# A change to a kernel

A Trainium2 kernel in raw Bass. Each change is traced through the code before it is run; then its result is given, and at the end why.

## The inputs

From the reference program:

~~~python
D_MODEL = 1024
BATCH = 1
SEQ = 1024
DEPTH = 2
DEC_BATCH = 8
DEC_SEQ = 1
PAST_LEN = 2048
PAGE_SIZE = 128
N_MIXERS = 2
HEAD_DIM = 64
RWKV_HEADS = D_MODEL // HEAD_DIM
DECAY_LORA = 64
AAA_LORA = 64
GATE_LORA = 128
N_MIX_VEC = 6
ATT_HEADS = D_MODEL // HEAD_DIM
KV_HEADS = 4
GROUP = ATT_HEADS // KV_HEADS
WINDOW = 128
ATT_BLOCK = 128
ROPE_DIM = HEAD_DIM // 4
ROPE_THETA = 500000.0
D_FF = 4 * D_MODEL
N_RWKV = (DEPTH + N_MIXERS - 1) // N_MIXERS
N_ATTN = DEPTH // N_MIXERS
NORM_EPS = 1e-6
LNX_EPS = 64e-5
N_ADA = 6
kernel_name = 'rwkv7_swa_sink_hybrid_decode_step'
~~~

The reference program's inputs, by name, type and shape:

~~~text
x_prompt: float32 [1, 1024, 1024]
x_sample: float32 [8, 1, 1024]
c_prompt: float32 [1, 1024]
c_sample: float32 [8, 1024]
state_wkv: float32 [1, 8, 16, 64, 64]
state_shift: float32 [1, 8, 1024]
cache_k: float32 [1, 8, 128, 4, 64]
cache_v: float32 [1, 8, 128, 4, 64]
norm1_g: float32 [2, 1024]
norm2_g: float32 [2, 1024]
ada_w: float32 [2, 1024, 6144]
ada_b: float32 [2, 6144]
mlp_up: float32 [2, 1024, 4096]
mlp_down: float32 [2, 4096, 1024]
final_g: float32 [1024]
rw_mix: float32 [1, 6, 1024]
rw_wr: float32 [1, 1024, 1024]
rw_wk: float32 [1, 1024, 1024]
rw_wv: float32 [1, 1024, 1024]
rw_wo: float32 [1, 1024, 1024]
rw_w0: float32 [1, 1024]
rw_w1: float32 [1, 1024, 64]
rw_w2: float32 [1, 64, 1024]
rw_a0: float32 [1, 1024]
rw_a1: float32 [1, 1024, 64]
rw_a2: float32 [1, 64, 1024]
rw_g1: float32 [1, 1024, 128]
rw_g2: float32 [1, 128, 1024]
rw_kk: float32 [1, 1024]
rw_ka: float32 [1, 1024]
rw_rk: float32 [1, 16, 64]
rw_lnx_g: float32 [1, 1024]
rw_lnx_b: float32 [1, 1024]
at_wqkv: float32 [1, 1024, 1536]
at_bqkv: float32 [1, 1536]
at_wo: float32 [1, 1024, 1024]
at_sink: float32 [1, 16]
~~~

## The kernel

This version passes the check below. Parts that the changes do not touch are left out, as marked.

~~~python
from contextlib import ExitStack, contextmanager
import numpy as np
import concourse.bass as bass
from concourse import mybir
F32 = mybir.dt.float32
F32R = mybir.dt.float32r
ALU = mybir.AluOpType
ACT = mybir.ActivationFunctionType
AX = mybir.AxisListType.X
D = 1024
DB = D // 128
SEQ = 1024
DEC = 8
NV = 1 + DEC
# ... lines 15 to 17 left out
HD = 64
HEADS = D // HD
C = 64
NCH = SEQ // C
# ... lines 22 to 77 left out
    def __init__(self, eng, sem, per=0, i=0, base=0):
        self.eng, self.sem, self.n = eng, sem, 0
# ... lines 80 to 85 left out
class Net:
    def semaphore(self, name):
# ... lines 88 to 91 left out
    net.sems = []
# ... lines 93 to 99 left out
def build(nc, io):
    with ExitStack() as root:
        net = Net()
        net.nc, net.io = nc, io
        def sb(name, shape, dt=F32):
            return root.enter_context(nc.sbuf_tensor(name, shape, dt))
        net.const = sb("const", [128, CONST_N])
        net.param = sb("param", [128, 3 * 128])
        net.mod = sb("mod", [128, 2 * N_ADA * DB, NV])
        net.gain = sb("gain", [128, 5, DB, NV])
        def scratch(name, shape):
            return nc.dram_tensor(name, shape, F32).ap()
        net.scratch = scratch
        net.x_saved = scratch("x_saved", [128, DB, TOK])
        net.hx_saved = scratch("hx_saved", [128, DB, 1 + TOK])
        net.sL, net.sLm, net.sA, net.sG, net.sRt, net.sAt, net.sBt, net.sKt, net.sBS, net.sBV = (
            scratch("scr_" + n, [DB, 128, TOK]) for n in ("L", "Lm", "A", "G", "Rt", "At", "Bt", "Kt", "BS", "BV"))
        net.sM = scratch("scr_M", [NCH, DB, 128, C])
        net.sT = scratch("scr_T", [NCH, DB, 128, C])
        net.sV = scratch("scr_V", [TOK, D])
        net.sY = scratch("scr_Y", [TOK, D])
        net.sSmp = scratch("scr_Smp", [6, DEC, D])
        with ExitStack() as rwkv:
            net.sprev = rwkv.enter_context(nc.sbuf_tensor("sprev", [128, DB, DEC], F32))
            net.pend = rwkv.enter_context(nc.sbuf_tensor("pend", [128, DB, NCH], F32))
# ... lines 125 to 149 left out
        net.X = sb("X", [128, DB, TOK])
# ... lines 151 to 179 left out
def operands(net, ctx, tag, with_weights=True):
    nc = net.nc
    net.HH = ctx.enter_context(nc.sbuf_tensor(f"{tag}_HH", [128, DB, TOK], F32R))
    net.HL = ctx.enter_context(nc.sbuf_tensor(f"{tag}_HL", [128, DB, TOK], F32R))
# ... lines 184 to 187 left out
    net.wraw = ctx.enter_context(nc.sbuf_tensor(f"{tag}_wraw", [128, 2, DB, 128], F32))
    net.wH = ctx.enter_context(nc.sbuf_tensor(f"{tag}_wH", [128, 2, DB, 128], F32R))
    net.wL = ctx.enter_context(nc.sbuf_tensor(f"{tag}_wL", [128, 2, DB, 128], F32R))
# ... lines 191 to 193 left out
def stage_start(net):
# ... lines 195 to 199 left out
    with ExitStack() as ctx:
        def sb(name, shape, dt=F32):
            return ctx.enter_context(nc.sbuf_tensor(name, shape, dt))
        def sem(name):
            return net.semaphore(name)
# ... lines 205 to 212 left out
        tp = [ctx.enter_context(nc.psum_tensor(f"tp{i}", [128, 4, 128], F32)) for i in range(2)]
# ... lines 214 to 221 left out
        s_dv = sem("s_dv")
        ident = c_(net, "ident")
# ... lines 224 to 227 left out
        def _(sp):
# ... lines 229 to 238 left out
            for l in range(2):
                with sp.Fori(0, per_layer) as g:
                    for k in range(8):
                        sp.wait_ge(s_acc, g + l * per_layer + 1)
                        sp.dma_start(ada_w[:, k, :], io["ada_w"][l, k * 128:(k + 1) * 128, bass.ds(g * GROUP, GROUP)]).then_inc(s_w[k], 16)
# ... lines 244 to 291 left out
        def _(dve):
# ... lines 293 to 316 left out
            with dve.Fori(0, groups) as g:
# ... lines 318 to 320 left out
                dve.tensor_tensor(
# ... lines 322 to 324 left out
                    ALU.add).then_inc(s_mod, 1)
            dve.wait_ge(s_mod, groups + 1)
            for n, (name, l, part) in enumerate([("norm1_g", 0, 1), ("norm2_g", 0, 4), ("norm1_g", 1, 1), ("norm2_g", 1, 4)]):
# ... lines 328 to 330 left out
                dve.scalar_tensor_tensor(out=net.gain[:, n], in0=scale, scalar=1.0, in1=g, op0=ALU.add, op1=ALU.mult).then_inc(s_dv, 1)
            at = PARAM_AT["final_g"]
            dve.tensor_copy(net.gain[:, 4], net.param[:, at:at + DB].unsqueeze(2).to_broadcast([128, DB, NV])).then_inc(s_dv, 1)
# ... lines 334 to 337 left out
class Norm:
    def __init__(self, net, ctx, tag, gain, shift, keep=None, split=True, sq=None, rs=None, ps=None):
        nc = net.nc
        self.net, self.gain, self.shift, self.keep, self.split = net, gain, shift, keep, split
        sem = lambda name: net.semaphore(f"{tag}_{name}")
# ... lines 343 to 348 left out
        self.s_smp, self.s_dv = sem("smp"), sem("dv")
# ... lines 350 to 357 left out
        net = self.net
# ... lines 359 to 375 left out
    def dve(self, dve):
        net = self.net
        dve.wait_ge(self.s_used, DB)
        dve.tensor_scalar(tiles(self.rs[:]), self.ps[:, :, 0:TT], 1.0 / D, EPS, ALU.mult, ALU.add).then_inc(self.s_mean, 1)
# ... lines 380 to 382 left out
        for b in range(DB):
# ... lines 384 to 395 left out
            dve.tensor_tensor(h[:, SEQ:TOK], h[:, SEQ:TOK], self.shift[:, b, 1:NV], ALU.add).then_inc(self.s_smp, 1)
# ... lines 397 to 401 left out
        net = self.net
# ... lines 403 to 407 left out
    def __init__(self, net, ctx, tag, cols=128):
        nc = net.nc
        self.net, self.cols = net, cols
        sem = lambda name: net.semaphore(f"{tag}_{name}")
# ... lines 412 to 419 left out
        net = self.net
# ... lines 421 to 428 left out
        net = self.net
# ... lines 430 to 447 left out
def add_gated(dve, net, pan, p, m, gate, tmp, s_free, s_tmp, n_before):
# ... lines 449 to 452 left out
        ins = dve.scalar_tensor_tensor(out=X[:, a:z], in0=pan.acc[:, n, 0:z - a], scalar=blk(gate, m)[:, 0:1], in1=X[:, a:z], op0=ALU.mult, op1=ALU.add)
# ... lines 454 to 457 left out
    dve.tensor_tensor(X[:, SEQ:TOK], X[:, SEQ:TOK], tmp, ALU.add).then_inc(s_free, 1)
def stage_mlp(net, layer):
# ... lines 460 to 463 left out
    with ExitStack() as ctx:
        def sb(name, shape, dt=F32):
            return ctx.enter_context(nc.sbuf_tensor(f"mlp{layer}_{name}", shape, dt))
        def sem(name):
            return net.semaphore(f"mlp{layer}_{name}")
# ... lines 469 to 537 left out
def stage_norm1_rwkv(net):
    nc, io = net.nc, net.io
    with ExitStack() as ctx:
        norm = Norm(net, ctx, "rn", net.gain[:, 0], mod_part(net, 0, 0), keep=net.hx[:, :, 1:1 + TOK], split=False)
        sem = lambda name: net.semaphore(f"rn_{name}")
        srow = ctx.enter_context(nc.sbuf_tensor("shift_rows", [DEC, D], F32))
        last = ctx.enter_context(nc.sbuf_tensor("last_rows", [NV, D], F32))
        tp = [ctx.enter_context(nc.psum_tensor(f"rn_tp{i}", [128, 4, 128], F32)) for i in range(2)]
        s_in, s_tp, s_prev, s_last, s_out, s_zero = sem("in"), sem("tp"), sem("prev"), sem("last"), sem("out"), sem("zero")
        ident = c_(net, "ident")
        block = ctx.enter_context(nc.Block())
        @block.sync
        def _(sp):
# ... lines 551 to 553 left out
            sp.dma_start(io["out_shift_prompt"].rearrange("a b d -> (a b) d"), last[0:1, :]).then_inc(s_out, 16)
            sp.dma_start(io["out_shift_sample"].rearrange("a b d -> (a b) d"), last[1:NV, :]).then_inc(s_out, 16)
# ... lines 556 to 558 left out
        def _(pe):
# ... lines 560 to 567 left out
            for n in range(2):
                pe.wait_ge(s_prev, n + 1)
                for q in range(4):
                    ins = pe.transpose(tp[n][0:NV, q, :], net.hx[:, 4 * n + q, SEQ:SEQ + NV], ident)
# ... lines 572 to 576 left out
        def _(dve):
            dve.memset(net.hx[:, :, 0:1], 0.0).then_inc(s_zero, 1)
# ... lines 579 to 582 left out
            for n in range(2):
                dve.wait_ge(s_tp, n + 3)
                dve.tensor_copy(last[:, n * 512:(n + 1) * 512].rearrange("v (q c) -> v q c", q=4), tp[n][0:NV, :, :]).then_inc(s_last, 2)
class Mix:
    def __init__(self, net, ctx, tag, which, s_hx=None):
        self.net, self.at, self.s_hx = net, PARAM_AT["rw_mix"] + 8 * which, s_hx
        sem = lambda name: net.semaphore(f"{tag}_{name}")
# ... lines 590 to 595 left out
    def dve(self, dve):
        net = self.net
# ... lines 598 to 600 left out
        for b in range(DB):
# ... lines 602 to 609 left out
            dve.scalar_tensor_tensor(out=d, in0=d, scalar=net.param[:, self.at + b:self.at + b + 1], in1=h, op0=ALU.mult, op1=ALU.add).then_inc(self.s_xm, 1)
# ... lines 611 to 613 left out
def stage_lora(net, which):
    nc, io = net.nc, net.io
    tag = f"lora_{which}"
    R = {"w": 64, "a": 64, "g": 128}[which]
# ... lines 618 to 620 left out
    with ExitStack() as ctx:
        def sb(name, shape, dt=F32):
            return ctx.enter_context(nc.sbuf_tensor(f"{tag}_{name}", shape, dt))
        def sem(name):
            return net.semaphore(f"{tag}_{name}")
# ... lines 626 to 634 left out
        s_out, s_dv, s_ready = sem("sig"), sem("dv"), sem("ready")
# ... lines 636 to 685 left out
        def _(dve):
# ... lines 687 to 690 left out
            if which == "w":
                chain = Chain(dve, s_dv)
                dve.wait_ge(s_w2, 32)
                for b in range(DB):
# ... lines 695 to 699 left out
                    chain.link(dve.tensor_tensor_scan(L, start[:], o, 0.0, ALU.mult, ALU.add))
                    dve.tensor_tensor(o, L, o, ALU.subtract).then_inc(s_ready, 1)
def stage_r(net):
    nc, io = net.nc, net.io
    with ExitStack() as ctx:
        def sb(name, shape, dt=F32):
            return ctx.enter_context(nc.sbuf_tensor(f"r_{name}", shape, dt))
        def sem(name):
            return net.semaphore(f"r_{name}")
# ... lines 709 to 743 left out
        def _(dve):
# ... lines 745 to 751 left out
            with dve.Fori(0, DB // 2) as j:
                for s in range(2):
                    dve.wait_ge(s_P, j * 2 + s + 1)
                    dve.wait_ge(s_st[s], j * 16 + 16)
                    for n in range(NT):
                        pan.summed(dve, j * 2 + s, n)
                        t = slice(n * TT, (n + 1) * TT)
# ... lines 759 to 762 left out
def stage_k(net):
    nc, io = net.nc, net.io
    with ExitStack() as ctx:
        def sb(name, shape, dt=F32):
            return ctx.enter_context(nc.sbuf_tensor(f"k_{name}", shape, dt))
        def sem(name):
            return net.semaphore(f"k_{name}")
# ... lines 770 to 778 left out
        M = sb("M", [128, NCH, C])
        pM = ctx.enter_context(nc.psum_tensor("k_pM", [128, NCH, C], F32))
        s_M, s_Mev, s_Mst = sem("M"), sem("Mev"), sem("Mst")
        ps = ctx.enter_context(nc.psum_tensor("k_ps", [128, NT, 512], F32))
        s_ld, s_st, s_bst = [sem("ld0"), sem("ld1")], [sem("st0"), sem("st1")], sem("bst")
        s_sq, s_exp, s_ln, s_inv, s_bsev = sem("sq"), sem("exp"), sem("ln"), sem("inv"), sem("bsev")
        s_m, s_out, s_bq, s_dv, s_ssr = sem("max"), sem("out"), sem("bonus"), sem("dv"), sem("ss_read")
# ... lines 786 to 790 left out
        def col(name, b):
            at = PARAM_AT[name]
            return net.param[:, bass.ds(b + at, 1)]
        @block.sync
        def _(sp):
            def body(b, s, i):
# ... lines 797 to 800 left out
                for buf, src in ((A, net.sA), (L, net.sL), (Lm, net.sLm), (Rt, net.sRt)):
                    sp.dma_start(buf[:, s, :], row(src, b)).then_inc(s_ld[s], 16)
            around(sp, body)
        @block.gpsimd
        def _(pool):
            with pool.Fori(0, DB // 2) as j:
                for s in range(2):
                    pan.split(pool, j * 2 + s, s, j)
        @block.tensor
        def _(pe):
            def bonus(b):
                pe.wait_ge(s_bq, b + 1)
                pe.wait_ge(s_ssr, b + 1)
# ... lines 814 to 822 stand in the diff
                        ins = pe.matmul(pM[r, c, :], A[r, s, t], Lm[r, s, t], start=True, stop=True, skip_group_check=True, tile_position=(64 * h, 64 * h))
                ins.then_inc(s_M, 1)
            def squares(b):
                pe.wait_ge(s_bsev, b + 1)
                for n in range(NT):
                    pe.wait_ge(s_sq, b * NT + n + 1)
                    ins = pe.matmul(ps[:, n, 0:TT], headsum, inv[:, n * TT:(n + 1) * TT], start=True, stop=True)
                ins.then_inc(s_ss, 1)
            def body(b, s, i):
# ... lines 832 to 841 stand in the diff
        def _(act):
            def bonus_out(b):
                act.wait_ge(s_bsum, b + 1)
                act.wait_ge(s_bst, b * 16 + 16)
                act.activation(tiles(bs[:]), ps[:, :, 0:TT], ACT.Copy).then_inc(s_bsev, 1)
                act.wait_ge(s_bsev, b + 2)
                act.dma_start(row(net.sBS, b), bs[:]).then_inc(s_bst, 16)
            def save_systems(b):
                act.wait_ge(s_Mev, b + 2)
                act.dma_start(net.sM[:, bass.ds(b, 1)].rearrange("c a p t -> p c (a t)"), M[:]).then_inc(s_Mst, 16)
            def body(b, s, i):
                first = isinstance(b, int) and b == 0
                for n in range(NT):
                    t = slice(n * TT, (n + 1) * TT)
# ... lines 856 to 862 left out
                for n in range(NT):
                    t = slice(n * TT, (n + 1) * TT)
                    act.activation(inv[:, t], k[:, t], ACT.Square, scale=col("rw_kk", b)).then_inc(s_sq, 1)
                act.wait_ge(s_ld[s], i * 64 + 64)
                act.activation(blk(net.pend, b), L[:, s, C - 1:SEQ:C], ACT.Exp).then_inc(s_exp, 1)
# ... lines 868 to 888 left out
        def _(dve):
# ... lines 890 to 901 left out
            dve.tensor_scalar(omka[:], ka, -1.0, 1.0, ALU.mult, ALU.add).then_inc(s_dv, 1)
            at = CONST_AT["lt"]
            lt = net.const[:, at:at + C].unsqueeze(1).to_broadcast([128, NCH, C])
# ... lines 905 to 908 left out
            def body(b, s, i):
# ... lines 910 to 914 left out
                dve.wait_ge(s_ld[s], i * 64 + 64)
                dve.wait_ge(s_st[1 - s], (i + s) * 48 + 48)
                ch.link(dve.tensor_scalar(am[:], a, col("rw_ka", b), omka[:, bass.ds(b, 1)], ALU.mult, ALU.add))
# ... lines 918 to 941 left out
def stage_v(net):
    nc, io = net.nc, net.io
    with ExitStack() as ctx:
        def sb(name, shape, dt=F32):
            return ctx.enter_context(nc.sbuf_tensor(f"v_{name}", shape, dt))
        def sem(name):
            return net.semaphore(f"v_{name}")
# ... lines 949 to 962 left out
        Z, tmp = sb("Z", [128, 2, C * C]), sb("tmp", [128, 2, 1024])
# ... lines 964 to 966 left out
        ident = c_(net, "ident")
        w = io["rw_wv"][0]
        half = NCH // 2
        systems = lambda t: t.rearrange("(g c) b (r s) t -> g (c b r) (s t)", g=2, r=2)
        block = ctx.enter_context(nc.Block())
        @block.sync
        def _(sp):
            for g in range(2):
                sp.dma_start(Z[:, g, :], systems(net.sM)[g]).then_inc(s_M, 16)
# ... lines 976 to 981 left out
            for g in range(2):
                sp.wait_ge(s_z, 4 * (C - 2) - 1 + g)
                sp.wait_ge(s_diag, 1)
                sp.dma_start(systems(net.sT)[g], Z[:, g, :]).then_inc(s_zst, 16)
# ... lines 986 to 999 left out
        def _(pe):
            def turn(b, s):
                pe.wait_ge(s_v, b * NT + NT)
                for h in range(2):
                    pe.wait_ge(s_tev, b * 3 + h + 1)
                    for q in range(4):
                        t = (4 * h + q) * 128
                        ins = pe.transpose(tb[h][:, q, :], v[:, s, t:t + 128], ident)
                    ins.then_inc(s_t, 1)
                pe.wait_ge(s_tev, b * 3 + 3)
                pe.transpose(tb[2][0:DEC, 0, :], v[:, s, SEQ:TOK], ident).then_inc(s_t, 1)
# ... lines 1011 to 1017 left out
        def _(act):
            def out(b):
# ... lines 1020 to 1026 left out
                cols = net.sV[:, bass.ds(b * 128, 128)]
# ... lines 1028 to 1033 left out
            def body(b, s, i):
# ... lines 1035 to 1037 left out
                for n in range(NT):
                    t = slice(n * TT, (n + 1) * TT)
# ... lines 1040 to 1057 left out
        def _(dve):
# ... lines 1059 to 1067 left out
            for s in range(1, C - 1):
                for g in range(2):
                    z = Z[:, g, :].rearrange("p (u t) -> p u t", t=C)
                    if n >= 2:
                        dve.wait_ge(s_z, n - 1)
                    shape = [128, s, C - 1 - s]
                    p = tmp[:, g, 0:s * (C - 1 - s)].rearrange("p (u t) -> p u t", u=s)
                    dve.tensor_tensor(p, z[:, 0:s, s:s + 1].to_broadcast(shape), z[:, s:s + 1, s + 1:C].to_broadcast(shape), ALU.mult).then_inc(s_z, 1)
                    n += 1
                for g in range(2):
                    z = Z[:, g, :].rearrange("p (u t) -> p u t", t=C)
                    shape = [128, s, C - 1 - s]
                    p = tmp[:, g, 0:s * (C - 1 - s)].rearrange("p (u t) -> p u t", u=s)
                    dve.wait_ge(s_z, n - 1)
                    dve.tensor_tensor(z[:, 0:s, s + 1:C], z[:, 0:s, s + 1:C], p, ALU.add).then_inc(s_z, 1)
                    n += 1
            dve.memset(Z[:, :, 0:C * C:C + 1], 1.0).then_inc(s_diag, 1)
def stage_samples(net):
    nc, io = net.nc, net.io
    with ExitStack() as ctx:
        def sb(name, shape, dt=F32):
            return ctx.enter_context(nc.sbuf_tensor(f"step_{name}", shape, dt))
        def sem(name):
            return net.semaphore(f"step_{name}")
# ... lines 1092 to 1094 left out
        S, tmp = sb("S", [128, HD, HD]), sb("tmp", [128, HD, HD])
        sa, y = sb("sa", [128, HD]), sb("y", [128, HD])
        tb = [ctx.enter_context(nc.psum_tensor(f"step_tb{i}", [128, 4, 128], F32)) for i in range(2)]
        s_in, s_S, s_t, s_tev, s_rows, s_vec, s_dv, s_out = sem("in"), sem("S"), sem("t"), sem("tev"), sem("rows"), sem("vec"), sem("dv"), sem("out")
        ident = c_(net, "ident")
        block = ctx.enter_context(nc.Block())
        @block.sync
        def _(sp):
            for i, src in enumerate((net.sAt, net.sRt, net.sBt, net.sKt)):
                sp.dma_start(cols[:, i], src[:, :, SEQ:TOK].rearrange("b p t -> p b t")).then_inc(s_in, 16)
            sp.dma_start(S[:], io["state_wkv"][0].rearrange("s h i j -> (s h) i j")).then_inc(s_S, 16)
# ... lines 1106 to 1112 left out
            sp.dma_start(io["out_wkv_sample"][0].rearrange("s h i j -> (s h) i j"), S[:]).then_inc(s_out, 16)
# ... lines 1114 to 1116 left out
        def _(pe):
            pe.wait_ge(s_in, 64)
            for n in range(10):
# ... lines 1120 to 1122 left out
                for q in range(4):
                    src = cols[:, i, 4 * h + q, :] if i < 4 else net.Ps[:, 4 * h + q, :]
                    ins = pe.transpose(tb[n % 2][0:DEC, q, :], src, ident)
# ... lines 1126 to 1132 left out
        def _(dve):
            ch = Chain(dve, s_dv)
            At, Rt, Bt, Kt, P, V = (vec[:, i, :] for i in range(6))
            shape = [128, HD, HD]
            along_j = lambda x: x.unsqueeze(1).to_broadcast(shape)
            along_i = lambda x: x.unsqueeze(2).to_broadcast(shape)
            dve.wait_ge(s_S, 16)
            dve.wait_ge(s_vec, 96)
            ch.link(dve.tensor_tensor(tmp[:], S[:], along_j(At), ALU.mult))
            ch.link(dve.tensor_reduce(sa[:], tmp[:], AX, ALU.add))
            ch.link(dve.tensor_tensor(tmp[:], along_i(sa[:]), along_j(Bt), ALU.mult))
            ch.link(dve.tensor_tensor(S[:], S[:], tmp[:], ALU.add))
            ch.link(dve.tensor_tensor(tmp[:], along_i(V), along_j(Kt), ALU.mult))
            ch.link(dve.tensor_tensor(S[:], S[:], tmp[:], ALU.add))
            ch.link(dve.tensor_tensor(tmp[:], S[:], along_j(Rt), ALU.mult))
            ch.link(dve.tensor_reduce(y[:], tmp[:], AX, ALU.add))
            ch.link(dve.tensor_tensor(S[:], S[:], along_j(P), ALU.mult))
            dve.sem_inc(s_dv, 3)
def stage_scan(net):
    nc, io = net.nc, net.io
    Q = DB // 2
    BODY = 4
    with ExitStack() as ctx:
        def sb(name, shape, dt=F32):
            return ctx.enter_context(nc.sbuf_tensor(f"c_{name}", shape, dt))
        def sem(name):
            return net.semaphore(f"c_{name}")
        ARI = sb("ARI", [128, 2, DB, 3, 2, C])
        BK = sb("BK", [128, 2, 2, 2, DB, 128])
        Z = sb("Z", [128, 2, 2, DB, C])
# ... lines 1163 to 1175 stand in the diff
        lt_at, le_at = CONST_AT["lt"], CONST_AT["le"]
        maskK = net.const[:, lt_at:lt_at + 192].unsqueeze(1).unsqueeze(1).to_broadcast([128, 2, 2, 192])
        maskB = net.const[:, le_at:le_at + 128].unsqueeze(1).to_broadcast([128, 4, 128])
        LOADS = 15
        Y0 = 3
        block = ctx.enter_context(nc.Block())
        def chunks(eng, work):
            with eng.Fori(0, NCH // BODY - 1) as i:
                for k in range(BODY):
                    work(i * BODY + k, k, i, False)
            for k in range(BODY):
                work(NCH - BODY + k, k, NCH // BODY - 1, k == BODY - 1)
        @block.sync
        def _(sp):
            sp.wait_ge(s_zero, 4)
            sp.wait_ge(s_zero2, 2)
            with sp.Fori(0, NCH // BODY) as i:
                for s in range(2):
                    two = i * 2 + s
                    sp.wait_ge(s_Y, two * 2 + 1)
                    t = bass.ds(two * 2 * C, 2 * C)
                    for n, src in enumerate((net.sAt, net.sRt)):
                        sp.dma_start(ARI[:, s, :, n].rearrange("p b c t -> p b (c t)"), src[:, :, t].rearrange("b p t -> p b t")).then_inc(s_ld[s], 16)
                    for n, src in enumerate((net.sBt, net.sKt)):
                        for h in range(2):
                            r = slice(64 * h, 64 * h + 64)
                            for c in range(2):
                                sp.dma_start(BK[r, s, c, n, :, r], src[:, r, bass.ds(two * 2 * C + c * C, C)].rearrange("b p t -> p b t")).then_inc(s_ld[s], 16)
                    for c in range(2):
                        rows = net.sV[bass.ds(two * 2 * C + c * C, C)].rearrange("t (b h d) -> h t b d", h=2, d=HD)
                        for h in range(2):
                            r = slice(64 * h, 64 * h + 64)
                            sp.dma_start(V[r, s, c, :, r], rows[h]).then_inc(s_ld[s], 16)
                    sp.dma_start(Z[:, s].rearrange("p c b t -> p (c b) t"), net.sT[bass.ds(two * 2, 2)].rearrange("c b p t -> p (c b) t")).then_inc(s_ld[s], 16)
        @block.gpsimd
# ... lines 1211 to 1216 stand in the diff
                h = b % 2
                return pe.matmul(out[64 * h:64 * h + 64, b // 2, :], lhsT, rhs, start=start, stop=stop, skip_group_check=True, tile_position=(0, 64 * h))
            def grams(c, k, i, half):
# ... lines 1220 to 1225 stand in the diff
                    pe.matmul(pB[:, q, :], BK[:, s, cc, 0, b, :], ARI[:, s, b, 1:3, cc, :], start=True, stop=True, skip_group_check=True)
                    ins = pe.matmul(pK[:, q // 2, (q % 2) * 192:(q % 2) * 192 + 192], BK[:, s, cc, 1, b, :], ARI[:, s, b, :, cc, :], start=True, stop=True, skip_group_check=True)
# ... lines 1228 to 1239 stand in the diff
                if not last:
                    grams(*ahead, 0)
                pe.wait_ge(s_Ua, c + 2)
                pe.wait_ge(s_Ud, c + 2)
                for b in range(DB):
                    ins = mm(pSA, b, Z[:, s, cc, b, :], U[:, b, :], b < 2, True)
                ins.then_inc(s_SA, 1)
# ... lines 1247 to 1265 stand in the diff
            pe.wait_ge(s_S, NCH + 1)
            for n in range(2):
                pe.wait_ge(s_Tev, n + 1)
                for q in range(4):
                    ins = pe.transpose(pT[:, q, :], S[:, 4 * n + q, :], ident)
                ins.then_inc(s_T, 1)
        def halves(h, out, src):
            for a in range(2):
                r = slice(64 * a, 64 * a + 64)
                yield out[r, h::2, r], src[64 * h:64 * h + 64, :, r]
        @block.scalar
        def _(act):
            def work(c, k, i, last):
                s = k % 2
                act.wait_ge(s_U, c + 1)
                for o, p in halves(0, U, pU):
                    ins = act.activation(o, p, ACT.Copy)
                ins.then_inc(s_Ua, 1)
                act.wait_ge(s_SA, c + 1)
                for o, p in halves(0, SA, pSA):
                    ins = act.activation(o, p, ACT.Copy)
                ins.then_inc(s_Sa, 1)
                act.wait_ge(s_Y, c + 1 + Y0)
                if k < 2:
                    act.wait_ge(s_yst[s], i * 64 + 32)
                else:
                    act.wait_ge(s_yst[s], i * 64 + 64)
                act.activation(Y[:, s], pY[:], ACT.Copy).then_inc(s_Yev, 1)
                act.wait_ge(s_Yev, c + 2)
                rows = net.sY[bass.ds(c * C, C)].rearrange("t (q h d) -> h t q d", h=2, d=128)
                for h in range(2):
                    act.dma_start(rows[h], Y[64 * h:64 * h + 64, s]).then_inc(s_yst[s], 16)
            chunks(act, work)
            for n in range(2):
                act.wait_ge(s_T, n + 1)
                act.activation(St[:, 4 * n:4 * n + 4, :], pT[:], ACT.Copy).then_inc(s_Tev, 1)
            act.wait_ge(s_Tev, 3)
            for h in range(2):
                r = slice(64 * h, 64 * h + 64)
                act.dma_start(io["out_wkv_prompt"][0, 0].rearrange("(b h) i j -> h i b j", h=2)[h], St[r, :, r]).then_inc(s_out, 16)
            for s in range(2):
                act.wait_ge(s_yst[s], NCH // 2 * 32 + 32)
            act.wait_ge(s_out, 32)
        @block.vector
# ... lines 1310 to 1326 stand in the diff
            def masked(c, g, half):
                dve.wait_ge(s_G, c * 2 + half + 1)
                b = slice(4 * half, 4 * half + 4)
                dve.tensor_tensor(G[:, g, b, 0:2].rearrange("p b i t -> p b (i t)"), pB[:], maskB, ALU.mult).then_inc(s_Gev, 1)
                dve.tensor_tensor(G[:, g, b, 2:5].rearrange("p (q b) i t -> p q b (i t)", q=2), pK[:, :, 0:384].rearrange("p q (b x) -> p q b x", b=2), maskK, ALU.mult).then_inc(s_Gev, 1)
            def work(c, k, i, last):
                g = k % 2
                dve.wait_ge(s_U, c + 1)
                for o, p in halves(1, U, pU):
                    ins = dve.tensor_copy(o, p)
                ins.then_inc(s_Ud, 1)
                if not last:
                    dve.wait_ge(s_Y, c + Y0)
                    masked(c + 1, 1 - g, 0)
                dve.wait_ge(s_SA, c + 1)
# ... lines 1342 to 1355 stand in the diff
                masked(0, 0, half)
            chunks(dve, work)
class Project:
    def __init__(self, net, ctx, tag, w, gate):
        self.net, self.w, self.gate = net, w, gate
        self.pan = Panels(net, ctx, tag)
        self.smp = ctx.enter_context(net.nc.sbuf_tensor(f"{tag}_smp", [128, DEC], F32))
        self.s_smp = net.semaphore(f"{tag}_smp")
    def sp(self, sp):
# ... lines 1365 to 1386 left out
def stage_rwkv_out(net):
    nc, io = net.nc, net.io
    with ExitStack() as ctx:
        def sb(name, shape, dt=F32):
            return ctx.enter_context(nc.sbuf_tensor(f"o_{name}", shape, dt))
        def sem(name):
            return net.semaphore(f"o_{name}")
# ... lines 1394 to 1400 left out
        s_var, s_dv = sem("var"), sem("dv")
        s_bg, s_aff, s_u, s_hi, s_lo = [sem("bg0"), sem("bg1")], sem("aff"), sem("u"), sem("hi"), sem("lo")
        ident = c_(net, "ident")
# ... lines 1404 to 1412 left out
        def _(sp):
            def load(t, s, i, n):
                sp.wait_ge(s_t, t * 2 + 2)
                sp.dma_start(rows[0:n, s, :], net.sY[bass.ds(t * 128, n)]).then_inc(s_y[s], 16)
# ... lines 1417 to 1432 left out
        def _(pe):
            pe.sem_inc(s_t, 4)
            def turn(t, s, i, n):
# ... lines 1436 to 1438 left out
                for h in range(2):
                    for q in range(4):
                        b = 4 * h + q
                        ins = pe.transpose(tb[2 * s + h][:, q, 0:n], rows[0:n, s, b * 128:(b + 1) * 128], ident[0:n, 0:n])
# ... lines 1443 to 1446 left out
        def _(act):
            act.sem_inc(s_tev, 4)
            def body(t, s, i, n):
                act.wait_ge(s_var, t + 1)
                act.activation(var[0:n], var[0:n], ACT.Sqrt).then_inc(s_root, 1)
                for h in range(2):
                    act.wait_ge(s_t, t * 2 + h + 5)
                    act.activation(yc[:, 4 * h:4 * h + 4, bass.ds(t * 128, n)], tb[2 * s + h][:, :, 0:n], ACT.Copy).then_inc(s_tev, 1)
            over_tiles(act, body)
            act.wait_ge(s_tev, 4 + 2 * (TILES + 1))
            with act.Fori(0, DB) as b:
                y = blk(yc, b)
                gain, shift = (net.param[:, bass.ds(b + PARAM_AT[n], 1)] for n in ("rw_lnx_g", "rw_lnx_b"))
# ... lines 1460 to 1464 left out
        def _(dve):
            proj.dve_start(dve)
            dve.sem_inc(s_lo, 2)
            def body(t, s, i, n):
# ... lines 1469 to 1472 left out
                bc = lambda x: x.unsqueeze(2).to_broadcast([n, HEADS, HD])
                dve.wait_ge(s_y[s], i * 16 + 16)
                ch.link(dve.tensor_reduce(m, y, AX, ALU.add))
# ... lines 1476 to 1478 left out
                ch.link(dve.tensor_reduce(v, q, AX, ALU.add))
                dve.tensor_scalar(v, v, 1.0 / HD, LNX_EPS, ALU.mult, ALU.add).then_inc(s_var, 1)
# ... lines 1481 to 1486 left out
            with dve.Fori(0, DB // 2) as j:
                for s in range(2):
# ... lines 1489 to 1492 left out
                    dve.tensor_tensor(y, y, bv[:, s, :], ALU.add).then_inc(s_u, 1)
# ... lines 1494 to 1500 left out
def stage_qkv(net):
    nc, io = net.nc, net.io
    with ExitStack() as ctx:
        def sb(name, shape, dt=F32):
            return ctx.enter_context(nc.sbuf_tensor(f"q_{name}", shape, dt))
        def sem(name):
            return net.semaphore(f"q_{name}")
# ... lines 1508 to 1515 left out
        s_ang, s_x, s_t, s_tev, s_sw, s_rot, s_dv, s_kd = sem("ang"), sem("x"), sem("t"), sem("tev"), sem("sw"), sem("rot"), sem("dv"), sem("kd")
        s_vd = sem("vd")
        ident, swap = c_(net, "ident"), c_(net, "swap")
# ... lines 1519 to 1541 left out
        def _(pe):
            def turn(v):
                pe.wait_ge(s_x, v * NT + NT)
                for n in range(3):
                    pe.wait_ge(s_tev, 3 * v + n + 1)
                    for q in range(4 if n < 2 else 1):
                        cols, t = (128, (4 * n + q) * 128) if n < 2 else (DEC, SEQ)
                        ins = pe.transpose(tb[(3 * v + n) % 2][0:cols, q, :], kv[:, v, t:t + cols], ident)
# ... lines 1550 to 1573 left out
        def _(act):
            def add_bias(p, x, at):
                for n in range(NT):
                    pan.summed(act, p, n)
                    act.activation(x[:, n * TT:(n + 1) * TT], pan.acc[:, n, 0:TT], ACT.Identity, bias=net.param[:, bass.ds(at, 1)]).then_inc(s_x, 1)
# ... lines 1579 to 1584 left out
            for v in range(2):
                for n in range(3):
                    act.wait_ge(s_t, 3 * v + n + 1)
                    bank, cols = tb[(3 * v + n) % 2], slice(v * 128, (v + 1) * 128)
# ... lines 1589 to 1597 left out
        def _(dve):
# ... lines 1599 to 1610 left out
            def rotate(p, x):
                dve.wait_ge(s_x, p * NT + NT)
                for n in range(NT):
# ... lines 1614 to 1620 left out
                    dve.tensor_tensor(x[:, t], x[:, t], tmp[:, n % 2, :], ALU.add).then_inc(s_dv, 1)
# ... lines 1622 to 1631 left out
def stage_attend_samples(net):
    nc, io = net.nc, net.io
    with ExitStack() as ctx:
        def sb(name, shape, dt=F32):
            return ctx.enter_context(nc.sbuf_tensor(f"as_{name}", shape, dt))
        def sem(name):
            return net.semaphore(f"as_{name}")
# ... lines 1639 to 1642 left out
        R = sb("R", [128, WIN + 1])
# ... lines 1644 to 1649 left out
        s_ck, s_cv, s_sink, s_zero, s_out = sem("ck"), sem("cv"), sem("sink"), sem("zero"), sem("out")
        s_t, s_tev, s_q, s_ST, s_STev, s_R, s_dv = sem("t"), sem("tev"), sem("q"), sem("ST"), sem("STev"), sem("R"), sem("dv")
        s_e, s_P, s_PT, s_PTev, s_O, s_k, s_kev = sem("e"), sem("P"), sem("PT"), sem("PTev"), sem("O"), sem("k"), sem("kev")
        s_hi = sem("hi")
        ident, ones = c_(net, "ident"), c_(net, "ones")
# ... lines 1655 to 1672 left out
        def _(pe):
# ... lines 1674 to 1698 left out
            pe.transpose(pR[:, 0:WIN], ST[:], ident).then_inc(s_R, 1)
            pe.wait_ge(s_P, 2)
            pe.matmul(pB[:, 0:128], ones, diag[:], start=True, stop=True)
            pe.transpose(pST[:, 128:256], R[:, 0:WIN], ident).then_inc(s_PT, 1)
# ... lines 1703 to 1732 left out
        def _(dve):
            ch = Chain(dve, s_dv)
            dve.memset(qd[:], 0.0).then_inc(s_zero, 1)
            dve.memset(pd[:], 0.0).then_inc(s_zero, 1)
            dve.wait_ge(s_zero, 2)
            for a in range(2):
# ... lines 1739 to 1741 left out
                dve.tensor_tensor(pd[r].rearrange("p s (k j) a -> p s k j a", j=2)[:, :, :, :, a], q.rearrange("p s (k j) -> p s k j", j=2),
                                  net.Kd[r, :, SEQ:TOK].rearrange("p k s -> p s k").unsqueeze(3).to_broadcast([64, DEC, KV, 2]), ALU.mult).then_inc(s_q, 1)
# ... lines 1744 to 1756 left out
            dve.tensor_scalar(diag[:], ident, R[:, WIN:WIN + 1], None, ALU.mult).then_inc(s_P, 1)
# ... lines 1758 to 1769 left out
def stage_attend(net):
    nc, io = net.nc, net.io
    TILES = SEQ // 128
    with ExitStack() as ctx:
        def sb(name, shape, dt=F32):
            return ctx.enter_context(nc.sbuf_tensor(f"at_{name}", shape, dt))
        def sem(name):
            return net.semaphore(f"at_{name}")
        mask, sink = sb("mask", [128, 256]), sb("sink", [128, HEADS])
        S = sb("S", [128, 2, 4, 256])
# ... lines 1780 to 1785 left out
        s_qs, s_vs, s_zero = sem("qs"), sem("vs"), sem("zero")
        s_in, s_s, s_sev, s_nm, s_e, s_P = sem("in"), sem("s"), sem("sev"), sem("nm"), sem("e"), sem("P")
        s_t, s_tev, s_o, s_hi, s_lo, s_dv, s_dv2 = sem("t"), sem("tev"), sem("o"), sem("hi"), sem("lo"), sem("dv"), sem("dv2")
        ident = c_(net, "ident")
# ... lines 1790 to 1807 left out
        def _(sp):
            sp.dma_start(mask[:], io["const_mask"]).then_inc(s_in, 16)
            sp.dma_start(sink[:], io["at_sink"].to_broadcast([128, HEADS])).then_inc(s_in, 16)
        @block.gpsimd
        def _(pool):
            def queries(t, k):
                if not (isinstance(t, int) and t == 0 and k < 2):
                    pool.wait_ge(s_s, t * KV + k - 1)
                for a in range(2):
                    r = slice(64 * a, 64 * a + 64)
                    pool.tensor_copy(Qs[r, k % 2, a::2], net.Q[r, 2 * k:2 * k + 2, bass.ds(t * 128, 128)]).then_inc(s_qs, 1)
                    pool.wait_ge(s_qs, (t * KV + k) * 2 + a + 1)
            pool.memset(Qs[:], 0.0).then_inc(s_zero, 1)
            pool.wait_ge(s_zero, 1)
            queries(0, 0)
            queries(0, 1)
            def work(t, k, at):
                if at(2):
                    queries(*at(2))
                n, first = keys(t)
                if not (isinstance(t, int) and t == 0 and k < 2):
                    pool.wait_ge(s_o, t * KV + k)
                pool.tensor_copy(Vs[:, k % 2, 0:n], net.Vt[:, bass.ds(first, n), k * HD:(k + 1) * HD]).then_inc(s_vs, 1)
            steps(pool, work)
        @block.tensor
        def _(pe):
# ... lines 1834 to 1861 left out
            def work(t, k, at):
                if at(2):
                    scores(*at(2))
                if at(-1):
                    values(*at(-1))
                turn(t, k)
# ... lines 1868 to 1870 left out
        def _(act):
# ... lines 1872 to 1885 left out
            def high(t, k):
                act.wait_ge(s_o, t * KV + k + 2)
                act.activation(net.HH[:, 2 * k:2 * k + 2, bass.ds(t * 128, 128)], pO[k % 2][:], ACT.Copy).then_inc(s_hi, 1)
            exps(0, 0)
            def work(t, k, at):
                if at(1):
                    exps(*at(1))
                turned(t, k)
                if at(-1):
                    high(*at(-1))
# ... lines 1896 to 1898 left out
        def _(dve):
# ... lines 1900 to 1904 left out
            def masked(t, k):
# ... lines 1906 to 1912 left out
                dve.scalar_tensor_tensor(out=S[:, s, :, 0:n * 128], in0=pS[s][:, :, 0:n * 128], scalar=SCALE, in1=m, op0=ALU.mult, op1=ALU.add).then_inc(s_sev, 1)
                dve.wait_ge(s_sev, u + 3)
                dve.tensor_reduce(mx[:, s], S[:, s, :, 0:n * 128], AX, ALU.max).then_inc(s_dv, 1)
# ... lines 1916 to 1920 left out
            def normal(t, k):
# ... lines 1922 to 1925 left out
                dve.tensor_tensor(den[:, s], den[:, s], es[:, s], ALU.add).then_inc(s_dv2, 1)
# ... lines 1927 to 1930 left out
                dve.tensor_tensor(x, x, den[:, s].unsqueeze(2).to_broadcast([128, 4, n * 128]), ALU.mult).then_inc(s_P, 1)
# ... lines 1932 to 1936 left out
            def work(t, k, at):
                if at(1):
                    masked(*at(1))
                normal(t, k)
                if at(-2):
                    low(*at(-2))
# ... lines 1943 to 1959 left out
def stage_final(net):
    nc, io = net.nc, net.io
    with ExitStack() as ctx:
        y = ctx.enter_context(nc.sbuf_tensor("f_y", [128, DB, TOK], F32))
        rows = ctx.enter_context(nc.sbuf_tensor("f_rows", [128, 2, D], F32))
        zero = ctx.enter_context(nc.sbuf_tensor("f_zero", [128, DB, NV], F32))
        norm = Norm(net, ctx, "fn", net.gain[:, 4], zero[:], keep=y, split=False)
        tb = [ctx.enter_context(nc.psum_tensor(f"f_tb{i}", [128, 4, 128], F32)) for i in range(4)]
        s_zero, s_t, s_tev, s_out = net.semaphore("f_zero"), net.semaphore("f_t"), net.semaphore("f_tev"), [net.semaphore("f_out0"), net.semaphore("f_out1")]
        ident = c_(net, "ident")
# ... lines 1970 to 1977 left out
        def _(sp):
            def out(t, s, i, n):
# ... lines 1980 to 1982 left out
                else:
                    sp.dma_start(io["out_y_prompt"][0, bass.ds(t * 128, 128)], rows[:, s, :]).then_inc(s_out[s], 16)
# ... lines 1985 to 2001 left out
        def _(act):
            act.wait_ge(s_zero, 1)
# ... lines 2004 to 2011 left out
        def _(dve):
# ... lines 2013 to 2015 left out
            dve.memset(zero[:], 0.0).then_inc(s_zero, 1)
            dve.wait_ge(s_zero, 1)
# ... lines 2018 to 2038 left out
~~~

## The check

Each version is built for the chip and then run in the instruction-level simulator with its race detector on. The run must end, and the outputs must be finite and agree with the reference within bounds. A version can fail by a data race, a semaphore race, a deadlock, NaN or inf, wrong values, a read of memory that it has not written, or a refusal by the build. The simulator fills memory that was never written with NaN and refuses most reads of bytes that still belong to an earlier tile.

## Change 1, to the kernel above

~~~diff
--- before.py
+++ after.py
@@ -814,9 +814,10 @@
                 for n in range(NT):
                     ins = pe.matmul(ps[:, n, 0:TT], headsum, inv[:, n * TT:(n + 1) * TT], start=True, stop=True)
                 ins.then_inc(s_bsum, 1)
-            def systems(b, s):
+            def systems_ready(b):
                 pe.wait_ge(s_out, b + 3)
                 pe.wait_ge(s_Mev, b + 1)
+            def systems(b, s):
                 for c in range(NCH):
                     for h in range(2):
                         r, t = slice(64 * h, 64 * h + 64), slice(c * C, (c + 1) * C)
@@ -832,10 +833,12 @@
                 pan.multiply(pe, b, s, net.HH, net.HL)
                 if not (isinstance(b, int) and b == 0):
                     bonus(b - 1)
+                    systems_ready(b - 1)
                 squares(b)
                 if not (isinstance(b, int) and b == 0):
                     systems(b - 1, 1 - s)
             around(pe, body)
+            systems_ready(DB - 1)
             bonus(DB - 1)
             systems(DB - 1, 1)
         @block.scalar
@@ -1163,13 +1166,16 @@
         V = sb("V", [128, 2, 2, DB, 128])
         G = sb("G", [128, 2, DB, 5, C])
         S, U, SA = sb("S", [128, DB, 128]), sb("U", [128, DB, 128]), sb("SA", [128, DB, 128])
+        Sd = sb("Sd", [128, DB, 128])
+        eye = sb("eye", [128, C])
         Y = sb("Y", [128, 2, Q, 128])
         St = sb("St", [128, DB, 128])
         pU, pSA, pD, pY, pB, pT = (ctx.enter_context(nc.psum_tensor(f"c_p{n}", [128, Q, 128], F32)) for n in ("U", "A", "D", "Y", "B", "T"))
         pK = ctx.enter_context(nc.psum_tensor("c_pK", [128, 2, 512], F32))
-        s_zero, s_zero2, s_id, s_ld = sem("zero"), sem("zero2"), sem("id"), [sem("ld0"), sem("ld1")]
+        s_zero, s_zero2, s_ld = sem("zero"), sem("zero2"), [sem("ld0"), sem("ld1")]
         s_U, s_SA, s_D, s_Y, s_G, s_Gev = sem("U"), sem("SA"), sem("D"), sem("Y"), sem("G"), sem("Gev")
-        s_Ua, s_Ud, s_Sa, s_Sd, s_S, s_dv = sem("Ua"), sem("Ud"), sem("Sa"), sem("Sd"), sem("S"), sem("dv")
+        s_Ua, s_Ud, s_Sa, s_Sd, s_S = sem("Ua"), sem("Ud"), sem("Sac"), sem("Sdc"), sem("S")
+        s_dec, s_Sd, s_eye = sem("dec"), sem("Sd"), sem("eye")
         s_Yev, s_yst = sem("Yev"), [sem("yst0"), sem("yst1")]
         s_T, s_Tev, s_out = sem("T"), sem("Tev"), sem("out")
         ident = c_(net, "ident")
@@ -1211,6 +1217,21 @@
         def _(pool):
             pool.memset(BK[:, 1], 0.0).then_inc(s_zero2, 1)
             pool.memset(V[:], 0.0).then_inc(s_zero2, 1)
+            pool.wait_ge(s_eye, 2)
+            def work(c, k, i, last):
+                s, cc = k // 2, k % 2
+                decay = net.pend[:, :, bass.ds(c, 1)]
+                pool.wait_ge(s_S, c + 1)
+                pool.wait_ge(s_D, c + 1)
+                pool.tensor_tensor(Sd[:], S[:], decay.to_broadcast([128, DB, 128]), ALU.mult).then_inc(s_Sd, 1)
+                if not last:
+                    diagonal(c + 1, (k + 1) % BODY)
+            def diagonal(c, k):
+                pool.wait_ge(s_Y, c + 1)
+                pool.tensor_tensor(ARI[:, k // 2, :, 2, k % 2, :], eye[:].unsqueeze(1).to_broadcast([128, DB, C]),
+                                   net.pend[:, :, bass.ds(c, 1)].to_broadcast([128, DB, C]), ALU.mult).then_inc(s_dec, 1)
+            diagonal(0, 0)
+            chunks(pool, work)
         @block.tensor
         def _(pe):
             def mm(out, b, lhsT, rhs, start, stop):
@@ -1220,6 +1241,7 @@
                 s, cc = k // 2, k % 2
                 if half == 0 and cc == 0:
                     pe.wait_ge(s_ld[s], i * 16 * LOADS + 16 * LOADS)
+                pe.wait_ge(s_dec, c + 1)
                 pe.wait_ge(s_Gev, c * 4 + half * 2 + 2)
                 for q in range(4):
                     b = 4 * half + q
@@ -1228,12 +1250,13 @@
                 ins.then_inc(s_G, 1)
             def chunk(c, k, i, last):
                 s, cc, g = k // 2, k % 2, k % 2
-                pe.wait_ge(s_Gev, c * 4 + 6)
                 pe.wait_ge(s_S, c + 1)
                 pe.wait_ge(s_Ua, c + 1)
                 pe.wait_ge(s_Ud, c + 1)
                 for b in range(DB):
                     mm(pU, b, ARI[:, s, b, 0, cc, :], S[:, b, :], b < 2, False)
+                pe.wait_ge(s_Gev, c * 4 + 6)
+                for b in range(DB):
                     ins = mm(pU, b, G[:, g, b, 2, :], V[:, s, cc, b, :], False, True)
                 ins.then_inc(s_U, 1)
                 ahead = (c + 1, (k + 1) % BODY, i + (k + 1) // BODY)
@@ -1247,19 +1270,19 @@
                 pe.wait_ge(s_Yev, c + 1)
                 for b in range(DB):
                     mm(pD, b, G[:, g, b, 4, :], V[:, s, cc, b, :], b < 2, False)
+                for b in range(DB):
                     mm(pY, b, ARI[:, s, b, 1, cc, :], S[:, b, :], b < 2, False)
-                    mm(pY, b, G[:, g, b, 3, :], V[:, s, cc, b, :], False, False)
                 pe.wait_ge(s_Sa, c + 2)
                 pe.wait_ge(s_Sd, c + 2)
                 for b in range(DB):
                     ins = mm(pD, b, G[:, g, b, 1, :], SA[:, b, :], False, True)
                 ins.then_inc(s_D, 1)
                 for b in range(DB):
+                    mm(pY, b, G[:, g, b, 3, :], V[:, s, cc, b, :], False, False)
                     ins = mm(pY, b, G[:, g, b, 0, :], SA[:, b, :], False, True)
                 ins.then_inc(s_Y, 1)
                 if not last:
                     grams(*ahead, 1)
-            pe.wait_ge(s_id, 4)
             for half in range(2):
                 grams(0, 0, 0, half)
             chunks(pe, chunk)
@@ -1310,17 +1333,14 @@
         def _(dve):
             for buf in (BK[:, 0], U[:], SA[:], S[:]):
                 dve.memset(buf, 0.0).then_inc(s_zero, 1)
-            for s in range(2):
-                for h in range(2):
-                    r = slice(64 * h, 64 * h + 64)
-                    for c in range(2):
-                        ins = dve.tensor_copy(ARI[r, s, :, 2, c], ident[r, r].unsqueeze(1).to_broadcast([64, DB, C]))
-                    ins.then_inc(s_id, 1)
+            for h in range(2):
+                r = slice(64 * h, 64 * h + 64)
+                dve.tensor_copy(eye[r], ident[r, r]).then_inc(s_eye, 1)
             dve.wait_ge(s_zero, 4)
             dve.sem_inc(s_S, 1)
             dve.sem_inc(s_Y, Y0)
             dve.sem_inc(s_Gev, 2)
-            for x in (s_Yev, s_Ua, s_Ud, s_Sa, s_Sd, s_Tev):
+            for x in (s_Yev, s_Ua, s_Ud, s_Sa, s_Sd, s_Tev, s_D):
                 dve.sem_inc(x, 1)
             for s in range(2):
                 dve.sem_inc(s_yst[s], 32)
@@ -1342,14 +1362,12 @@
                 for o, p in halves(1, SA, pSA):
                     ins = dve.tensor_copy(o, p)
                 ins.then_inc(s_Sd, 1)
-                dve.wait_ge(s_D, c + 1)
+                dve.wait_ge(s_D, c + 2)
+                dve.wait_ge(s_Sd, c + 1)
                 for h in range(2):
-                    for o, p in halves(h, S, pD):
-                        ins = dve.tensor_tensor(o, p, o, ALU.add)
-                        ins.then_inc(s_dv, 1)
-                dve.wait_ge(s_dv, c * 4 + 4)
-                decay = net.pend[:, :, bass.ds(c, 1)].to_broadcast([128, DB, 128])
-                dve.tensor_tensor(S[:], S[:], decay, ALU.mult).then_inc(s_S, 1)
+                    for (o, p), (d, _) in zip(halves(h, S, pD), halves(h, Sd, pD)):
+                        ins = dve.tensor_tensor(o, p, d, ALU.add)
+                ins.then_inc(s_S, 1)
                 if not last:
                     masked(c + 1, 1 - g, 1)
             for half in range(2):
~~~

### Trace

1. The hunks, in order.
- stage_k PE: `systems` is split. The waits on `s_out` and `s_Mev` become `systems_ready`, called before `squares(b)`, and before `bonus(DB - 1)` at the tail.
- stage_scan buffers: `Sd` [128, DB, 128] and `eye` [128, C] are added. `s_id` and `s_dv` go. The semaphores named "Sac", "Sdc", "dec", "Sd" and "eye" appear.
- Pool: waits `s_eye`, runs `diagonal(0, 0)`, then per chunk writes `Sd` and the next diagonal into `ARI[:, s, :, 2, cc, :]`.
- PE `grams`: a wait on `s_dec`.
- PE `chunk`: the `s_Gev` wait moves between the two pU loops, and the `G[..., 3, :]` pY products move after the pD products.
- PE start: the wait on `s_id` is removed.
- DVE setup: `eye` is filled instead of the ARI identities, and `s_D` is pre-incremented by 1.
- DVE `work`: S = pD + Sd, with waits `s_D >= c+2` and `s_Sd >= c+1`.

2. stage_k. `systems_ready(b - 1)` waits `s_out >= b + 2` and `s_Mev >= b`, the same numbers as before. Could `squares(b)` be needed for `s_out` of block b-1? By its index, squares(b) serves block b, and bonus(b-1) is issued before the new wait. At the tail the wait precedes `bonus(DB - 1)`. Whether DVE's last `s_out` needs that bonus lies in the DVE lines left out, and no printed line shows such a cycle.

3. Algebra. The old update was (S + D)·decay. The new one is S·decay + D', where D' uses G components 1 and 4. Those come from BK times ARI component 2, now `eye` scaled by `pend[p, b, c]`. For head h, out[(h,t), j] = BK[64h+j, (h,t)]·pend[64h+j, b], so partition 64h+j of S receives the right decay. The two mask views still multiply component 2 by the same constants. The value is equivalent.

4. Diagonal slot reuse. `diagonal(c, k)` waits `s_Y >= c + 1`. With Y0 = 3, that needs c-2 completed chunks, so chunk c-3 is done. The slot was last read by the grams of chunk c-4, issued before chunk c-4's own products. The Trainium skill's TensorE page states that MATMULs complete in program order, so those reads are finished. For c = 0, 1 and 2 the initial 3 meets the wait, and those slots have no earlier reader. DMA writes only components n = 0 and 1 of ARI, so the bytes are disjoint. `s_dec` reaches c+1 exactly after diagonal(c), which is what `grams` waits for. This closes.

5. `eye`. Two DVE copies, partitions 0-63 and 64-127, each add 1 to `s_eye`. Pool waits for 2 before its first read. Every operand of the new Pool instructions (S, pend, Sd, eye, ARI) is SBUF, so the ban on PSUM for GpSimd is respected. Sd and eye add 4352 bytes. Const, param and the other live buffers are partly unseen, so a total cannot be formed.

6. Moved matmuls. pY starts with the `ARI[..., 1, cc, :]` product, with start for b = 0 and b = 1, which covers partitions 0-63 and 64-127. All later pY products have start False. pD and pU keep their first-product starts. Accumulation is unchanged. The V reads of pY finish before `s_Y`, which gates the loads.

7. Semaphore names. Which object does each variable hold? First `s_Ua, s_Ud, s_Sa, s_Sd, s_S = sem("Ua"), sem("Ud"), sem("Sac"), sem("Sdc"), sem("S")`. The next line is `s_dec, s_Sd, s_eye = sem("dec"), sem("Sd"), sem("eye")`. The Python variable `s_Sd` is bound twice. Every closure after it sees only the semaphore "Sd", and "Sdc" is never used.

8. Users of that one semaphore:
- DVE setup: `dve.sem_inc(x, 1)` gives 1.
- DVE, after copying half of SA: `ins.then_inc(s_Sd, 1)`.
- Pool, after writing Sd: `.then_inc(s_Sd, 1)`.
- PE: `pe.wait_ge(s_Sd, c + 2)` before reading `SA[:, b, :]`.
- DVE: `dve.wait_ge(s_Sd, c + 1)` before reading Sd.

So there are two increments per chunk, from two engines, while each wait counts one per chunk.

9. Chunk 0. `s_Sd` = 1 after setup. Pool's work(0) waits `s_S >= 1` and `s_D >= 1`, both supplied by setup, so Pool computes Sd and raises `s_Sd` to 2 without any matmul. DVE's SA copy waits `s_SA >= 1`, which needs the loads, pU and pSA. Is Pool's increment ordered against DVE's SA increment? Pool waits on nothing that follows that copy, and DVE waits on nothing from Pool's Sd before it. The s_dec chain orders only diagonal(0), which precedes Sd(0) on Pool. The two increments are unordered, and PE's `s_Sd >= 2` can be met by either.

10. Consequence in chunk 0. PE also waits `s_Sa >= 2`, which covers only ACT's half (h = 0, even b). DVE's half (odd b) is no longer covered, so `mm(pD, b, G[:, g, b, 1, :], SA[:, b, :], ...)` can read while DVE writes. Likewise DVE's `s_Sd >= 1` is met by setup alone, or by its own SA increment, so the Sd read is not ordered after Pool's write.

11. Middle chunk, c = 5. After five chunks the value is 1 + 10 = 11. PE wants 7 and DVE wants 6, both already met. In the last chunk, c = 15, the value is at least 31 against 17 and 16. The waits protect nothing from c = 1 on. They never hang, since the count only runs ahead.

12. Can another wait restore the order? Pool's next Sd waits `s_S >= c + 2`, which follows DVE's update, but that does not order Sd(c) before the DVE read in chunk c. `s_D >= c + 2` comes from PE, which waits on the same merged semaphore, and the `s_dec` waits cover only diagonals. In work(c) Pool issues diagonal(c+1) after Sd(c), and PE's grams(c+1, 0) precede D(c). The Trainium skill's GPSIMD page says consecutive Pool instructions are not a barrier between the cores, but each core keeps its order over its own partitions, and the diagonal's completion needs all cores. Sd(c) may therefore be covered by way of `s_dec` and `s_D` when c is not last. That path also orders Pool's increment before PE's wait on some reasoning, but it gives no order between it and DVE's SA increment. PE's read of SA stays unprotected.

13. Weighing. The double binding makes one semaphore take unordered increments from Pool and DVE, with PE's first wait at c = 0 satisfiable by the wrong one. This holds on every schedule. The data race on the odd blocks of SA follows from it and depends on whether DVE's copy lags ACT's. Wrong values would come after that. The semaphore is compromised by the time of the first SA copy, before PE's read, so the forecast is a semaphore race, with a data race on SA as the nearest alternative.

Verdict before the run: it fails with a semaphore race (chance of passing: 3 in 100).

### Result

The version failed with a data race.

~~~text
RaceCondition: Single-core race (core 0)
READ(c_SA) without proper synchronization with prior op WRITE(c_SA) which is DVE instruction #674, but this READ is only synchronized with DVE instructions through #671.
Prior Instruction I-6270 : DVE TensorCopy wait:S[c_SA]>=R[DVE_tmp_6254] out=[dt.float32@c_SA_set+128:[[1024, 64], [256, 4], [1, 64]]] in=[dt.float32@c_pA_set+32768:[[512, 64], [128, 4], [1, 64]]] 
Current Instruction I-5317 :  PE Matmult out=[dt.float32@c_pD_set+32768:[[512, 64], [1, 128]]] in=[dt.float32@c_SA_set+128:[[1024, 128], [1, 128]], dt.float32@c_G_set+384:[[5120, 128], [1, 64]]] start_tensor_calc=False stop_tensor_calc=True tile_size=(128, 64) tile_position=(0, 64) 
~~~

## Trying a fix

Steps 7 and 10 found it: the double binding of `s_Sd` lets PE's I-5317 read block 1 of `c_SA` before DVE's #674 (I-6270) is covered, only #671 being ordered. Pool's `Sd` needs its own name, which frees "Sdc" for the copies.

~~~diff
--- before.py
+++ after.py
@@ -1176,5 +1176,5 @@
         s_U, s_SA, s_D, s_Y, s_G, s_Gev = sem("U"), sem("SA"), sem("D"), sem("Y"), sem("G"), sem("Gev")
         s_Ua, s_Ud, s_Sa, s_Sd, s_S = sem("Ua"), sem("Ud"), sem("Sac"), sem("Sdc"), sem("S")
-        s_dec, s_Sd, s_eye = sem("dec"), sem("Sd"), sem("eye")
+        s_dec, s_decayed, s_eye = sem("dec"), sem("Sd"), sem("eye")
         s_Yev, s_yst = sem("Yev"), [sem("yst0"), sem("yst1")]
         s_T, s_Tev, s_out = sem("T"), sem("Tev"), sem("out")
@@ -1224,5 +1224,5 @@
                 pool.wait_ge(s_S, c + 1)
                 pool.wait_ge(s_D, c + 1)
-                pool.tensor_tensor(Sd[:], S[:], decay.to_broadcast([128, DB, 128]), ALU.mult).then_inc(s_Sd, 1)
+                pool.tensor_tensor(Sd[:], S[:], decay.to_broadcast([128, DB, 128]), ALU.mult).then_inc(s_decayed, 1)
                 if not last:
                     diagonal(c + 1, (k + 1) % BODY)
@@ -1364,5 +1364,5 @@
                 ins.then_inc(s_Sd, 1)
                 dve.wait_ge(s_D, c + 2)
-                dve.wait_ge(s_Sd, c + 1)
+                dve.wait_ge(s_decayed, c + 1)
                 for h in range(2):
                     for (o, p), (d, _) in zip(halves(h, S, pD), halves(h, Sd, pD)):
~~~

`s_Sd` then starts at 1 and gains one per DVE copy, so PE's `c + 2` covers #674. `s_decayed` starts at 0 and gains one per Pool product, so DVE's `c + 1` covers `Sd(c)`. Pool's next write waits on `s_S`, after DVE's read. No semaphore or buffer is added. No cycle shows among `s_dec`, `s_D` and `s_Y`; the remaining risk is a hidden second fault, in values or in left-out lines. Chance of passing: 91 in 100.

The patched version passed the check.

The pass confirms that a semaphore of its own for Pool's `Sd` removes the race; the patched version was not run on a chip. The patch cures the fault and gives up no part of the change. "one per Pool product" in the forecast is too wide: each `Sd` product adds to `s_decayed`, while the diagonal products add to `s_dec`. "one per DVE copy" is too wide in the same way: each chunk's half takes two `tensor_copy` instructions, and only the second adds to `s_Sd`. #674 writes partitions 0-63, so it is the first of its pair, and the increment that covers it is on the copy after it. The rename was tested as a whole.

## Why change 1 failed

A wait for a count by itself protects a buffer only if the count cannot be reached before the buffer's writer has finished. Before the change, `s_Sd` had one binding; after setup's 1, only DVE's SA copies added to it, so PE's `pe.wait_ge(s_Sd, c + 2)` meant that copy.

A chip is exposed too: engines synchronise only through semaphores (the Trainium skill's architecture page), and nothing ordered PE's read after DVE's write.

The trace in hindsight. Steps 7, 8 and 10 found the cause and the racing pair. Step 9 went wrong: "The two increments are unordered". Step 12 repeated it, "no order between it and DVE's SA increment", and step 13 ranked a semaphore race first on that basis.

The chain was not followed to its end: Sd(c), diagonal(c+1), `pe.wait_ge(s_dec, c + 1)` in `grams`, pSA, `s_SA`, DVE's copy. Pool's increment therefore comes before DVE's in every chunk but the last, and Pool's next one waits on `s_S`. PE's wait is always met too early, which makes a data race. In chunk 15 the two increments are unordered, but PE's 17 and DVE's 16 were reached chunks earlier and both increments come after the ones counted, so no wait races with an increment there either.

Step 13's statement that the data race "depends on whether DVE's copy lags ACT's" is false as well: no wait orders PE's read after the copy on any schedule, and only whether the bytes read are stale depends on timing.

Step 10's statement that the read of Sd is not ordered after Pool's write is false for all chunks but the last, as step 12 half saw: the same chain covers it. Chunk 15 has no later diagonal, so there Sd would be unprotected; the patched version closes that with `dve.wait_ge(s_decayed, c + 1)`.

To carry over. When a new semaphore reuses an existing variable name, list every increment and wait on the final binding. Then follow the whole wait chain between the two incrementing engines: an increment that a wait did not count races with it only if it is ordered neither after the wait nor after the increments counted. Where no increment races, a wait met too early leaves a data race on the buffer it guarded, unless another chain of waits or an explicit drain orders that access.
